# A change to a kernel

A Trainium2 kernel in Tile. Each change is traced through the code before it is run; then its result is given, and at the end why.

## The inputs

From the reference program:

~~~python
D_MODEL = 1024
BATCH = 1
SEQ = 1024
DEPTH = 1
DEC_BATCH = 8
DEC_SEQ = 8
PAST_LEN = 4096
PAGE_SIZE = 128
HEAD_DIM = 64
CONV_WIDTH = 3
A_WIDTH = D_MODEL // 4
B_HEADS = (3 * D_MODEL // 8) // HEAD_DIM
C_Q_HEADS = (3 * D_MODEL // 8) // HEAD_DIM
C_KV_HEADS = C_Q_HEADS // 3
B_WIDTH = B_HEADS * HEAD_DIM
C_WIDTH = C_Q_HEADS * HEAD_DIM
C_KV_WIDTH = C_KV_HEADS * HEAD_DIM
MIX_WIDTH = A_WIDTH + B_WIDTH + C_WIDTH
IN_WIDTH = 3 * A_WIDTH + 3 * B_WIDTH + C_WIDTH + 2 * C_KV_WIDTH
DILATIONS = ((128, 1), (512, 4), (2048, 16))
B_WINDOW_MAX = 2048
C_WINDOW = 128
BLOCK = 128
D_FF = -(-8 * D_MODEL // (3 * 256)) * 256
EPS = 1e-6
ATTN_SCALE = HEAD_DIM ** -0.5
kernel_name = "hybrid_conv_dilated_swa_decoder_step"
_drawn_inputs = setup_inputs
def setup_inputs(seed: int = 0) -> dict:
    key = jax.random.key(seed)
    ks = iter(jax.random.split(key, 32))
    nrm = lambda shape, scale=1.0: jax.random.normal(next(ks), shape, jnp.float32) * scale
    wb = min(B_WINDOW_MAX, PAST_LEN)
    wc = min(C_WINDOW, PAST_LEN)
    return {
        "x_prompt": nrm((BATCH, SEQ, D_MODEL)),
        "x_sample": nrm((DEC_BATCH, DEC_SEQ, D_MODEL)),
        "state_conv": nrm((DEPTH, DEC_BATCH, CONV_WIDTH - 1, A_WIDTH)),
        "cache_b_k": nrm((DEPTH, DEC_BATCH, wb, B_HEADS, HEAD_DIM)),
        "cache_b_v": nrm((DEPTH, DEC_BATCH, wb, B_HEADS, HEAD_DIM)),
        "cache_c_k": nrm((DEPTH, DEC_BATCH, wc, C_KV_HEADS, HEAD_DIM)),
        "cache_c_v": nrm((DEPTH, DEC_BATCH, wc, C_KV_HEADS, HEAD_DIM)),
        "c_prompt": nrm((BATCH, D_MODEL)),
        "c_sample": nrm((DEC_BATCH, D_MODEL)),
        "w_mod": nrm((DEPTH, D_MODEL, 6 * D_MODEL), 0.5 * D_MODEL ** -0.5),
        "b_mod": nrm((DEPTH, 6 * D_MODEL), 0.02),
        "norm_mix": 1.0 + nrm((DEPTH, D_MODEL), 0.02),
        "norm_ffn": 1.0 + nrm((DEPTH, D_MODEL), 0.02),
        "w_in": nrm((DEPTH, D_MODEL, IN_WIDTH), D_MODEL ** -0.5),
        "conv_w": nrm((DEPTH, CONV_WIDTH, A_WIDTH), CONV_WIDTH ** -0.5),
        "sinks": nrm((DEPTH, C_Q_HEADS)),
        "w_out": nrm((DEPTH, MIX_WIDTH, D_MODEL), MIX_WIDTH ** -0.5),
        "w_gate_up": nrm((DEPTH, D_MODEL, 2 * D_FF), D_MODEL ** -0.5),
        "w_down": nrm((DEPTH, D_FF, D_MODEL), D_FF ** -0.5),
        "norm_final": 1.0 + nrm((D_MODEL,), 0.02),
    }
def setup_inputs(seed=0):
    import zlib
    import numpy as np
    out = dict(_drawn_inputs(seed))
    spreads = {}
    factors = {'norm_ffn': 8.0, 'sinks': 8.0, 'norm_final': 2.833}
    for name, (base, spread) in spreads.items():
        noise = np.random.default_rng([zlib.crc32(name.encode()), seed]).standard_normal(out[name].shape)
        drawn = base * np.exp(spread * noise) if base else spread * noise
        out[name] = __import__('jax').numpy.asarray(drawn.astype(out[name].dtype))
    for name, factor in factors.items():
        out[name] = (out[name] * factor).astype(out[name].dtype)
    return out
~~~

## The kernel

This version passes the check below. Parts that the changes do not touch are left out, as marked.

~~~python
from contextlib import ExitStack
import numpy as np
import concourse.bass as bass
import concourse.tile as tile
from concourse import mybir
F32 = mybir.dt.float32
F32R = mybir.dt.float32r
AF = mybir.ActivationFunctionType
OP = mybir.AluOpType
PSUM = bass.MemoryType.PSUM
D = 1024
KC = 8
SEQ = 1024
NS = 64
T = SEQ + NS
DB = 8
DS = 8
WB = 2048
MRAW = 16
ORDER0 = "x0 m0 w0 x1 x2 m1 x3 x4 m2 w1 x5 x6 m3 x7 w2 m4 m5 m6 m7".split()
EARLY = 3
SHB = "toto"
SQ_AFTER = ((0,), (1,), (2,), (3,), (4,), (5,), (6,), (7,))
RSTD_AFTER = 7
RSTD_P = 0
RAWB = 5
SPB = 4
HRAW = 7
SMB = 2
PTB = 1
MODN = (1, 1, 2, 0, 1, 1, 0, 1, 1, 2, 2, 2)
MOD2 = 0
NPRE = 2
UB = 1
NEARLY = 1
SILU = True
FADD = ("gggggggg", "gggggggg", "vvvvvvvv")
FPOOL = ((1, 3, 5, 7), (1, 3, 5, 7), (2, 5, 7))
NADD = tuple("gggggggg")
NSUB = tuple("gggggggg")
NPRI = 0
MERGE = (0,) * 16
# ... lines 43 to 45 left out
DFF = 2816
NFF = DFF // 128
EPS = 1e-6
BIG = 1.0e30
GRP = ((0, 366), (366, 366), (732, 356))
NB = 10
CONV_C = ((), (), ())
CONV_B = ((), (), (0, 1))
FF_GROUPS = ((0, 4), (20, 2), (4, 4), (8, 4), (12, 4), (16, 4))
def build(nc, tc, d):
    st = tc.tile_pool
    with st(name="const", bufs=1) as cst, st(name="rows", bufs=1) as rows, \
            st(name="act", bufs=1) as actp, st(name="stream", bufs=1) as stream, \
            st(name="psum", bufs=1, space=PSUM) as psum:
        _build(nc, tc, d, cst, rows, actp, stream, psum)
def _build(nc, tc, d, cst, rows, actp, stream, psum):
    V, S, G, PE, SP = nc.vector, nc.scalar, nc.gpsimd, nc.tensor, nc.sync
    state = {"n": 0, "copies": [], "sub": SUB1, "nb": 0}
    start = ExitStack()
    stp = start.enter_context(tc.tile_pool(name="start", bufs=1))
    def ps_tile(tag):
        bufs = {"g": 3, "s": 2, "t": 2, "o": 1}[tag]
        return psum.tile([128, 512], F32, tag=tag, bufs=bufs, name="ps_" + tag)
    def row(name):
        return rows.tile([128, T], F32, tag="row", bufs=10, name=name)
    def act_tile():
        return actp.tile([128, 2, KC, 366], F32R, tag="act", bufs=3, name="act")
    def halves(raw, cols, pool, tag, bufs, sub, sp=None):
        if sp is None:
            sp = pool.tile([128, 2, 512], F32R, tag=tag, bufs=bufs, name=tag)
        S.activation(sp[:, 0, :cols], raw[:, :cols], AF.Copy)
        sub.tensor_tensor(sp[:, 1, :cols], raw[:, :cols], sp[:, 0, :cols].bitcast(F32), op=OP.subtract)
        return sp
    def load(src, cols=512, pool=None, tag="wraw", bufs=RAWB):
        raw = (pool or stream).tile([128, 512], F32, tag=tag, bufs=bufs, name=tag)
        SP.dma_start(raw[:, :cols], src)
        return raw
    def split(src, sp=None):
        state["n"] += 1
        return halves(load(src), 512, stream, "wsp", SPB, G if state["n"] % state["sub"] == 0 else V, sp)
    def next_copy(after):
        if state["copies"]:
            with tc.issue_after(after.ins):
                dst, src = state["copies"].pop(0)
                S.dma_start(dst, src)
# ... lines 91 to 102 left out
    cT = stp.tile([128, KC, 9], F32, name="cT")
    S.dma_start(cT, d["cT"])
    sel = cst.tile([128, 9], F32, name="sel")
    S.dma_start(sel, d["sel"])
    ident = cst.tile([128, 128], F32, name="ident")
# ... lines 108 to 110 left out
    def mod_load(t, pool, bufs, tag="mraw"):
        mraw[t] = [load(d["wmod"][t, q], 512, pool, tag, bufs) for q in range(4)]
    biasT = cst.tile([128, 48], F32, name="biasT")
    G.dma_start(biasT, d["bT"])
    gT = cst.tile([128, 24], F32, name="gT")
    G.dma_start(gT, d["gT"])
    convw = cst.tile([128, 2, 3], F32, name="convw")
    G.dma_start(convw, d["convw"])
    sinkB = cst.tile([128, 6], F32, name="sinkB")
    G.dma_start(sinkB, d["sinkB"])
    sinkS = cst.tile([128, 3], F32, name="sinkS")
    G.dma_start(sinkS, d["sinkS"])
    ones = cst.tile([128, 1], F32, name="ones")
# ... lines 124 to 128 left out
    MOD = cst.tile([128, 48, 9], F32, name="MOD")
    csil = cst.tile([128, KC, 32], F32, name="csil")
    V.memset(csil, 0.0)
    S.activation(csil[:, :, 0:9], cT, AF.Silu)
    smp = {}
    for n in ("kc", "vc", "qc0", "qc1", "qc2", "k0", "q0", "v0", "k1", "q1", "v1", "k2", "q2", "v2"):
        smp[n] = cst.tile([128, NS], F32, name="smp_" + n)
    mixS = cst.tile([128, 8, NS], F32, name="mixS")
    mixs = [mixS[:, i, :] for i in range(8)]
    def bc(ap):
        return ap.to_broadcast([128, DB, DS])
    def bi(ap):
        return ap.rearrange("p (b i) -> p b i", b=DB)
    def modb(blk):
        return MOD[:, blk, 1:9][:, :, None].to_broadcast([128, DB, DS])
    MOD_TILES = [(8 + 2 * k, 9 + 2 * k) for k in range(4)] + [(2 * k, 1 + 2 * k) for k in range(4)] + \
                [(16 + 2 * k, 17 + 2 * k) for k in range(4)] + \
                [(24 + k, 32 + k) for k in range(8)] + [(40 + 2 * k, 41 + 2 * k) for k in range(4)]
    def mod_tile(t, bank="g"):
        ps = ps_tile(bank)
        raws = mraw.pop(t)
        first = None
        for k in range(2):
            for q in (3, 2, 1, 0):
                with tc.issue_after(first.ins) if first is not None else ExitStack():
                    ins = PE.matmul(ps[32 * q:32 * q + 32, :256], lhsT=csil[:, 2 * q + k, :],
                                    rhs=raws[q][:, k * 256:k * 256 + 256], start=(k == 0), stop=(k == 1))
                first = first or ins
        mod_out(t, ps, 128, ps)
    def mod_out(t, ps, m, ps2):
        ev = cst.tile([128, 256], F32, tag="modev", bufs=1, name="modev")
# ... lines 160 to 163 left out
        for j, blk in enumerate(MOD_TILES[t]):
# ... lines 165 to 169 left out
            else:
                V.tensor_scalar(MOD[:, blk, :], ps2[:, 256 + j * 16:265 + j * 16], biasT[:, blk:blk + 1], None,
                                op0=OP.add)
    def mm3(ps, sp, kcs, a, n, koff=0, first=True, last=True, acol=None):
        m = len(kcs)
        for j, (wk, ak) in enumerate(kcs):
            w_hi, w_lo = sp(0, wk), sp(1, wk)
            PE.matmul(ps[:, :n], lhsT=w_hi, rhs=a(0, ak), start=first and j == 0, stop=False)
            PE.matmul(ps[:, :n], lhsT=w_hi, rhs=a(1, ak), start=False, stop=False)
            PE.matmul(ps[:, :n], lhsT=w_lo, rhs=a(0, ak), start=False, stop=last and j == m - 1)
    def wsel(sp):
        w = sp.rearrange("p h (k c) -> p h k c", c=128)
        return lambda h, k: w[:, h, k, :]
    def asel(acts, g):
        n = GRP[g][1] + (state["nb"] if acts is h and g == 2 else 0)
        return n, lambda h, k: acts[g][:, h, k, :n]
    def gemm(src, acts, gs, evac):
        pss = {g: ps_tile("g") for g in gs}
        for hf in range(2):
            w = src(hf) if callable(src) else split(src[hf])
            for g in gs:
                n, a = asel(acts, g)
                mm3(pss[g], wsel(w), [(k, hf * 4 + k) for k in range(4)], a, n, first=(hf == 0), last=(hf == 1))
                if hf:
                    ins = evac(pss[g], g)
        return ins
    def inv_rms(pool, sums, n):
        v = pool.tile([128, n], F32, tag="ir_v", bufs=2, name="ir_v")
        y = pool.tile([128, n], F32, tag="ir_y", bufs=2, name="ir_y")
        t = pool.tile([128, n], F32, tag="ir_t", bufs=2, name="ir_t")
        V.tensor_scalar(v, sums, 1.0 / D, EPS, op0=OP.mult, op1=OP.add)
        S.activation(y, v, AF.Sqrt)
        V.reciprocal(y, y)
        V.tensor_mul(t, y, y)
        V.tensor_mul(t, t, v)
        V.tensor_scalar(t, t, -0.5, 1.5, op0=OP.mult, op1=OP.add)
        V.tensor_mul(y, y, t)
        return y
    h = [act_tile() for _ in range(3)]
    wraw = {}
    def early_split(b, i):
        state["n"] += 1
        raw = wraw[b, i] = load(d["w_in"][b, i], 512, stp, "eraw", 2 * EARLY)
        return halves(raw, 512, stream, "wsp", SPB, G if state["n"] % state["sub"] == 0 else V)
# ... lines 214 to 223 left out
    acc = stp.tile([128, 1152], F32, name="acc0")
    G.memset(acc[:, T:], 1.0)
    gps = [[ps_tile("g") for _ in range(3)], [ps_tile("s"), ps_tile("s"), ps_tile("t")]]
    def square(k):
        if k == 0:
            S.activation(acc[:, :T], xr[0], AF.Square)
        else:
            sq = row("sq")
            S.activation(sq, xr[k], AF.Square)
            V.tensor_add(acc[:, :T], acc[:, :T], sq)
    def first_rstd():
# ... lines 235 to 237 left out
        rr = inv_rms(stp, pss[:, :9], 9)
        rrow = row("rrow")
        for g in range(3):
            ps = ps_tile("o")
# ... lines 242 to 248 left out
    for k in range(KC):
# ... lines 250 to 252 left out
        ts = stp.tile([128, NS], F32, tag="tsx", bufs=2, name="tsx")
        V.tensor_tensor(bi(ts), bi(r[:, SEQ:]), modb(8 + k), op=OP.mult)
        for g, (c0, n) in enumerate(GRP):
# ... lines 256 to 271 left out
    def bias_tile():
        return cst.tile([128, 9], F32, tag="bias", bufs=4, name="bias")
    def evac_norm(ps, g, r, s, b, scale=None):
        c0, n = GRP[g]
        m = min(n, SEQ - c0)
        if g == 2:
            if state["nb"]:
                S.activation(b, ps[:, n:n + 9], AF.Copy, scale=scale or 1.0)
            if scale:
                V.scalar_tensor_tensor(s, ps[:, m:n], scale, rrow[:, SEQ:], op0=OP.mult, op1=OP.mult)
            else:
                V.tensor_tensor(s, ps[:, m:n], rrow[:, SEQ:], op=OP.mult)
        return V.tensor_tensor(r[:, c0:c0 + m], ps[:, :m], rrow[:, c0:c0 + m], op=OP.mult)
    def bias_s(b):
        return b[:, 1:9][:, :, None].to_broadcast([128, DB, DS])
    def evac_plain(ps, g, r, s, b, scale=None):
        c0, n = GRP[g]
        m = min(n, SEQ - c0)
        evac_norm(ps, g, r, s, b, scale)
        return add_bias(g, r, s, b, scale)
    def add_bias(g, r, s, b, scale):
        c0, n = GRP[g]
        m = min(n, SEQ - c0)
        ins = S.activation(r[:, c0:c0 + m], r[:, c0:c0 + m], AF.Identity, bias=b[:, 0:1], scale=scale or 1.0)
        if g == 2:
            V.tensor_tensor(bi(s), bi(s), bias_s(b), op=OP.add)
        return ins
    def proj(blk, evac):
        return gemm(d["w_in"][blk], h, (2, 0, 1), evac)
# ... lines 301 to 303 left out
    def late_mod(n):
        for _ in range(min(n, len(mods))):
            t = mods.pop(0)
            mod_load(t, stream, RAWB, "wraw")
            mod_tile(t)
    def proj_plain(blk, name):
        r = prow[name] = row("p_" + name)
        b = bias_tile()
        scale = -0.125 if name[0] == "q" else None
        next_copy(proj(blk, lambda ps, g: evac_plain(ps, g, r, smp[name], b, scale)))
        late_mod(MODN[prow_n[0]])
        prow_n[0] += 1
    early = [("kc", None), ("vc", None), ("qc0", -0.125), ("qc1", -0.125)][:EARLY]
    for i, (name, scale) in enumerate(early):
        r = prow[name] = row("p_" + name)
        if i < 2:
            for g in range(3):
                evac_norm(gps[i][g], g, r, smp[name], None, scale)
        else:
            gemm(lambda hf: early_split(i, hf), h, range(3),
                 lambda ps, g: evac_norm(ps, g, r, smp[name], None, scale))
    shT = stp.tile([128, KC, 32], F32, name="shT")
# ... lines 326 to 331 left out
    c0 = GRP[2][1]
# ... lines 333 to 336 left out
    for i, (name, scale) in enumerate(early):
        ps = ps_tile(SHB[i % 4])
        first = None
        for hf in range(2):
# ... lines 341 to 345 left out
        ev = stp.tile([128, 128], F32, tag="bev", bufs=2, name="bev")
# ... lines 347 to 353 left out
    mix = [None] * 8
    def conv_steps(a):
        u, cv = row("u"), row("cv")
        mix[a] = cv
        ext = cst.tile([128, DB, 10], F32, tag="ext", bufs=1, name="ext")
# ... lines 359 to 362 left out
        def times(ps, g, t, b, y, ys):
            c0, n = GRP[g]
            m = min(n, SEQ - c0)
            evac_norm(ps, g, t, t[:, SEQ:], b)
            ins = V.scalar_tensor_tensor(y[:, c0:c0 + m], t[:, c0:c0 + m], b[:, 0:1], y[:, c0:c0 + m],
                                         op0=OP.add, op1=OP.mult)
            if g == 2:
                V.tensor_tensor(bi(t[:, SEQ:]), bi(t[:, SEQ:]), bias_s(b), op=OP.add)
                V.tensor_tensor(ys, y[:, SEQ:], t[:, SEQ:], op=OP.mult)
            return ins
# ... lines 373 to 376 left out
        V.tensor_scalar(cv[:, :SEQ], u[:, :SEQ], w[2], None, op0=OP.mult)
        V.scalar_tensor_tensor(cv[:, 1:SEQ], u[:, 0:SEQ - 1], w[1], cv[:, 1:SEQ], op0=OP.mult, op1=OP.add)
        V.scalar_tensor_tensor(cv[:, 2:SEQ], u[:, 0:SEQ - 2], w[0], cv[:, 2:SEQ], op0=OP.mult, op1=OP.add)
        cs = bi(cv[:, SEQ:])
        V.tensor_scalar(cs, ext[:, :, 2:10], w[2], None, op0=OP.mult)
# ... lines 382 to 388 left out
    def conv(*a):
        for i in a:
            for _ in convs[i]:
                pass
    with tc.tile_pool(name="attn", bufs=1) as at:
        maskB = at.tile([128, SEQ], F32, name="maskB")
        SP.dma_start(maskB, d["maskB"])
        maskC = at.tile([128, 256], F32, name="maskC")
        SP.dma_start(maskC, d["maskC"])
        def kv_stacks(kn, vn):
            kr, vr = prow[kn], prow[vn]
            KH = []
            KL = at.tile([128, SEQ], F32R, tag="KL", bufs=1, name="KL")
            for hd in range(2):
                kh = at.tile([128, SEQ], F32R, tag="KH", bufs=2, name="KH")
                o = 64 * hd
                S.activation(kh[o:o + 64, :], kr[o:o + 64, :SEQ], AF.Copy)
                G.dma_start(kh[64 - o:128 - o, :], kh[o:o + 64, :])
                G.tensor_tensor(KL[o:o + 64, :], kr[o:o + 64, :SEQ], kh[o:o + 64, :].bitcast(F32),
                                op=OP.subtract)
                KH.append(kh)
            Vt = at.tile([128, 8, 2, 2, 64], F32R, tag="V", bufs=1, name="Vt")
            for q in range(2):
                ps = ps_tile("t")
                for k in range(4):
                    PE.transpose(ps[:, k * 128:(k + 1) * 128], vr[:, (q * 4 + k) * 128:(q * 4 + k + 1) * 128],
                                 ident)
                pv = ps.rearrange("p (k h d) -> p k h d", k=4, h=2)
                S.activation(Vt[:, q * 4:q * 4 + 4, :, 0, :], pv, AF.Copy)
                V.tensor_tensor(Vt[:, q * 4:q * 4 + 4, :, 1, :], pv,
                                Vt[:, q * 4:q * 4 + 4, :, 0, :].bitcast(F32), op=OP.subtract)
            return KH, KL, Vt
        def attend(qn, stacks, mixrow, sinks=None):
# ... lines 422 to 424 left out
            for hd in range(2):
                o = 64 * hd
                for j in range(4):
                    QS = at.tile([128, 256], F32R, tag="QS", bufs=3, name="QS")
                    qsrc = qr[o:o + 64, 256 * j:256 * j + 256]
                    S.activation(QS[o:o + 64, :], qsrc, AF.Copy)
                    G.tensor_tensor(QS[64 - o:128 - o, :], qsrc, QS[o:o + 64, :].bitcast(F32),
                                    op=OP.subtract)
                    P = []
                    for qi in range(2):
                        i = 2 * j + qi
                        k0 = max(0, i - 1) if windowed else 0
                        nk = (i + 1 - k0) * 128
                        Sb = at.tile([128, 1024], F32, tag="S", bufs=3, name="Sb")
                        st = at.tile([128, 8], F32, tag="st", bufs=4, name="st")
                        if nk <= 512:
                            segs = [(0, nk)]
                        else:
                            a = (nk // 256 + 1) // 2 * 256 if nk % 512 else 512
# ... lines 444 to 466 left out
                        S.activation(Sb[:, :ne], Sb[:, :ne], AF.Exp, scale=-1.0, bias=m,
                                     accum_out=st[:, 3:4])
                        V.reciprocal(st[:, 4:5], st[:, 3:4])
                        V.tensor_scalar(Sb[:, :nk], Sb[:, :nk], st[:, 4:5], None, op0=OP.mult)
                        P.append((Sb, k0))
                    po = ps_tile("o")
                    if windowed:
                        todo = [(2 * j, (0, 1)), (2 * j + 1, (1,))]
# ... lines 475 to 481 left out
                    for ch in chunks:
# ... lines 483 to 490 left out
                        PT = at.tile([128, 2, 512], F32R, tag="PT", bufs=3, name="PT")
                        S.activation(PT[:, 0, :col], pt[:, :col], AF.Copy)
                        V.tensor_tensor(PT[:, 1, :col], pt[:, :col], PT[:, 0, :col].bitcast(F32), op=OP.subtract)
                        for kb, c0, qis in lay:
# ... lines 495 to 501 left out
                    tmp = at.tile([64, 256], F32, tag="fold", bufs=2, name="fold")
# ... lines 503 to 506 left out
        SP.dma_start(d["kc_n"], smp["kc"])
        SP.dma_start(d["vc_n"], smp["vc"])
        stacks = kv_stacks("kc", "vc")
        for j in range(3):
            if 2 + j >= EARLY:
                proj_plain(2 + j, f"qc{j}")
            mix[5 + j] = prow[f"qc{j}"]
            attend(f"qc{j}", stacks, mix[5 + j], [sinkB[:, j:j + 1], sinkB[:, 3 + j:4 + j]])
# ... lines 515 to 526 left out
    mx, x1 = {}, {}
    def split_mix(g, dst):
        c0, n = GRP[g]
        m = min(n, SEQ - c0)
        for k in range(KC):
            S.activation(dst[:, 0, k, :m], mix[k][:, c0:c0 + m], AF.Copy)
            V.tensor_tensor(dst[:, 1, k, :m], mix[k][:, c0:c0 + m], dst[:, 0, k, :m].bitcast(F32), op=OP.subtract)
            if m < n:
                S.activation(dst[:, 0, k, m:n], mixs[k], AF.Copy)
                V.tensor_tensor(dst[:, 1, k, m:n], mixs[k], dst[:, 0, k, m:n].bitcast(F32), op=OP.subtract)
    state["sub"] = SUB2
    samp = ExitStack()
    sm = samp.enter_context(tc.tile_pool(name="samp", bufs=1))
    maskS = sm.tile([128, 1424], F32, name="maskS")
    SP.dma_start(maskS, d["maskS"])
    bm = sm.tile([128, DB], F32, name="bm")
    SP.dma_start(bm, d["bm"])
    QZ = [sm.tile([128, DB, 32], F32, name=f"QZ{i}") for i in range(2)]
    for q in QZ:
        G.memset(q, 0.0)
    px = sm.tile([128, 128], F32, name="px")
    G.memset(px, 0.0)
    vn = sm.tile([128, 4, 128], F32, name="vn")
    G.memset(vn, 0.0)
    ps = ps_tile("t")
# ... lines 552 to 554 left out
    def spread_q(name):
        state["q"] = state.get("q", 0) + 1
        Q = QZ[state["q"] % 2]
        for hd in range(2):
            o = 64 * hd
            for par in range(2):
                G.tensor_copy(Q[o:o + 64, par::2, par * 16 + hd * 8:par * 16 + hd * 8 + 8],
                              bi(smp[name])[o:o + 64, par::2])
        return Q
    def stream_in(src, w, par, new=None):
        raw = sm.tile([128, 4, 264], F32, tag="raw", bufs=HRAW, name="raw")
        SP.dma_start(raw[:, :, :w], src)
        if new is not None:
            G.tensor_copy(raw[:, :, w:w + 8], bi(smp[new])[:, par::2])
        return raw
    def scores(ps, n, Q, keys):
        for par in range(2):
            for j in range(4):
                PE.matmul(ps[32 * j:32 * j + 32, :n], lhsT=Q[:, 2 * j + par, :], rhs=keys[par][:, j, :n],
                          start=(par == 0), stop=(par == 1))
    def mins(ps, n, dst, mask, init, out):
        V.tensor_tensor_reduce(dst, ps[:, :n], mask, scale=1.0, scalar=init, op0=OP.add, op1=OP.min, accum_out=out)
    def probs(Sb, nk, st, m, sink=None):
# ... lines 578 to 586 left out
        PT = sm.tile([128, 11, 128], F32, tag="PTs", bufs=PTB, name="PTs")
        tiles = [Sb[:, k * 128:(k + 1) * 128] for k in range(nk // 128)] + [px]
# ... lines 589 to 595 left out
    def weigh(PT, st, values, nt, new, idx):
# ... lines 597 to 603 left out
        ob = sm.tile([128, 256], F32, tag="ob", bufs=1, name="ob")
# ... lines 605 to 613 left out
    def new_st():
        return sm.tile([128, 8], F32, tag="stb", bufs=2, name="stb")
    def scores_tile():
        return sm.tile([128, 1296], F32, tag="SM", bufs=SMB, name="SM")
    def sample_steps():
        kc = [stream_in(d["cck"][:, par::2], 128, par, "kc") for par in range(2)]
        vc = [stream_in(d["ccv"][:, par::2], 128, par) for par in range(2)]
        for j in range(3):
# ... lines 622 to 625 left out
            PT = probs(Sb, 128, st, st[:, 2:3], sinkS[:, j:j + 1])
            weigh(PT, st, lambda par, k: vc[par][:, :, :128], 1, 0, 5 + j)
            yield
        for p in range(3):
# ... lines 630 to 640 left out
            PT = probs(Sb, 1280, st, st[:, 2:3])
            yield
            held = {}
            def values(par, k):
                if (par, k // 2) not in held:
                    src = d["bv0"][p][:, :, k:k + 2] if k < 8 else d["bv1"][p][:, :, k - 2:k]
                    held[par, k // 2] = stream_in(src[par::2].rearrange("b p k f -> p b (k f)"), 256, par)
                return held[par, k // 2][:, :, (k % 2) * 128:(k % 2) * 128 + 128]
            weigh(PT, st, values, 10, 1 + p, 2 + p)
            yield
    def w_out(m, gs):
        c0, c1 = GRP[gs[0]][0], GRP[gs[-1]][0] + GRP[gs[-1]][1]
        x1[m] = mix[m]
        SP.dma_start(x1[m][:, c0:c1], d["xT"][m][:, c0:c1])
        gemm(d["w_out"][m], mx, gs, lambda ps, g: add_gated(m, g, ps, 16))
    tsp = cst
    def add_gated(m, g, ps, gate):
        c0, n = GRP[g]
        k = min(n, SEQ - c0)
        ins = V.scalar_tensor_tensor(x1[m][:, c0:c0 + k], ps[:, :k], MOD[:, gate + m, 0:1],
                                     x1[m][:, c0:c0 + k], op0=OP.mult, op1=OP.add)
        if g == 2:
            t = tsp.tile([128, NS], F32, tag="ts", bufs=2, name="ts")
            V.tensor_tensor(bi(t), bi(ps[:, k:n]), modb(gate + m), op=OP.mult)
            ins = V.tensor_tensor(x1[m][:, SEQ:], x1[m][:, SEQ:], t, op=OP.add)
        return ins
    scratch = {}
    def eng(c):
        return G if c == "g" else V
    def tmp():
        if "ff" in scratch:
            return scratch["ff"].tile([128, 366], F32, tag="tmp", bufs=4, name="tmp")
        scratch["i"] = i = (scratch.get("i", 0) + 1) % 13
        return scratch["free"][:, 768 + 366 * i:768 + 366 * (i + 1)]
    def acc_tile(g):
        if "ff" in scratch:
            return scratch["ff"].tile([128, 384], F32, tag="acc", bufs=2, name="acc")
        return scratch["free"][:, 384 * g:384 * g + 384]
    def rstd(g, adds):
        c0, n = GRP[g]
        acc = acc_tile(g)
        G.memset(acc[:, n:], 1.0)
        S.activation(acc[:, :n], x1[0][:, c0:c0 + n], AF.Square)
        for k in range(1, KC):
            sq = tmp()
            S.activation(sq[:, :n], x1[k][:, c0:c0 + n], AF.Square)
            eng(adds[k]).tensor_add(acc[:, :n], acc[:, :n], sq[:, :n])
        ps = ps_tile("t" if "ff" in scratch else "g")
        for t in range(3):
            PE.matmul(ps[:, t:t + 1], lhsT=acc[:, t * 128:(t + 1) * 128], rhs=ones, start=True, stop=True)
        y = inv_rms(cst, ps[:, :3], 3)
        r = ps_tile("s" if "ff" in scratch else "g")
        for t in range(3):
            PE.matmul(r[:, t * 128:(t + 1) * 128], lhsT=y[:, t:t + 1].to_broadcast([128, 128]), rhs=ident,
                      start=True, stop=True)
        return r
    h2 = [None] * 3
    def second_norm(g):
        c0, n = GRP[g]
        m = min(n, SEQ - c0)
        r = rstd(g, NADD)
        h2[g] = act_tile()
        for k in range(KC):
            t = tmp()
            hi, lo = h2[g][:, 0, k, :n], h2[g][:, 1, k, :n]
            shift = MOD[:, 24 + k, 0:1]
            V.scalar_tensor_tensor(t[:, :m], x1[k][:, c0:c0 + m], MOD[:, 32 + k, 0:1], r[:, :m],
                                   op0=OP.mult, op1=OP.mult)
            S.activation(hi[:, :m], t[:, :m], AF.Identity, bias=shift)
            V.scalar_tensor_tensor(lo[:, :m], t[:, :m], shift, hi[:, :m].bitcast(F32), op0=OP.add, op1=OP.subtract)
            if g == 2:
                V.tensor_tensor(t[:, m:n], x1[k][:, c0 + m:c0 + n], r[:, m:n], op=OP.mult)
                V.tensor_tensor(bi(t[:, m:n]), bi(t[:, m:n]), modb(32 + k), op=OP.mult)
                V.tensor_tensor(bi(t[:, m:n]), bi(t[:, m:n]), modb(24 + k), op=OP.add)
                S.activation(hi[:, m:n], t[:, m:n], AF.Copy)
                G.tensor_tensor(lo[:, m:n], t[:, m:n], hi[:, m:n].bitcast(F32), op=OP.subtract)
    def gate_up(f, u, hh, gs, silu=True):
        def ev_gate(ps, g):
            c0, n = GRP[g]
            if silu:
                return S.activation(u[:, c0:c0 + n], ps[:, :n], AF.Silu)
            S.activation(u[:, c0:c0 + n], ps[:, :n], AF.Tanh, scale=0.5)
            return V.scalar_tensor_tensor(u[:, c0:c0 + n], u[:, c0:c0 + n], 1.0, ps[:, :n], op0=OP.add, op1=OP.mult)
        def ev_up(ps, g):
            c0, n = GRP[g]
            if silu:
                ins = V.tensor_tensor(u[:, c0:c0 + n], u[:, c0:c0 + n], ps[:, :n], op=OP.mult)
            else:
                ins = V.scalar_tensor_tensor(u[:, c0:c0 + n], u[:, c0:c0 + n], 0.5, ps[:, :n], op0=OP.mult, op1=OP.mult)
            if hh is not None:
                split_hid(u, hh, c0, n)
            return ins
        ins = gemm(d["w_gu"][f, 0], h2, gs, ev_gate)
        if f not in copied:
            copied.add(f)
            next_copy(ins)
            next_copy(ins) if f < 8 else None
        gemm(d["w_gu"][f, 1], h2, gs, ev_up)
    copied = set()
    def split_hid(u, hh, c0, n):
        S.activation(hh[:, 0, c0:c0 + n], u[:, c0:c0 + n], AF.Copy)
        V.tensor_tensor(hh[:, 1, c0:c0 + n], u[:, c0:c0 + n], hh[:, 0, c0:c0 + n].bitcast(F32), op=OP.subtract)
    def down(w, m, g, hid):
        c0, n = GRP[g]
        ps = ps_tile("g")
        mm3(ps, w, [(k, k) for k in range(len(hid))], lambda hl, k: hid[k][:, hl, c0:c0 + n], n)
        add_gated(m, g, ps, 40)
    def down_steps(f0, hid, gs):
        if len(hid) == 4:
            for m in range(KC):
                w = wsel(split(d["w_dn"][f0 // 4, m]))
                for g in gs:
                    down(w, m, g, hid)
                yield
            return
        for q in range(4):
            w = wsel(split(d["w_dl"][q]))
            for m in range(2 * q, 2 * q + 2):
                for g in gs:
                    down(lambda hl, k: w(hl, m % 2 * 2 + k), m, g, hid)
            yield
    def down_all(f0, hid, gs):
        for _ in down_steps(f0, hid, gs):
            pass
    def ahead_steps():
# ... lines 766 to 771 left out
        scratch["free"] = actp.tile([128, 2 * KC * 366], F32, tag="act", bufs=3, name="free")
# ... lines 773 to 775 left out
        with tc.high_priority(offset=NPRI):
            second_norm(0)
        yield
        with tc.high_priority(offset=NPRI):
            second_norm(1)
        yield
        flat = act_tile().rearrange("p h k c -> p (h k c)")
        hid = [flat[:, f * 1464:f * 1464 + 1464].rearrange("p (h c) -> p h c", h=2)
               for f in range(4)]
        for f0, nf in FF_GROUPS[:NEARLY]:
# ... lines 786 to 798 left out
    FE = FF_GROUPS[NEARLY][0]
    with tc.tile_pool(name="mid", bufs=1) as mid:
        scratch["ff"] = mid
        state["sub"] = SUB3
        mx[2] = mid.tile([128, 2, KC, 366], F32R, name="mx2")
        split_mix(2, mx[2])
        for m in range(KC):
            w_out(m, (2,))
        second_norm(2)
        first = [row("u_ff") for _ in range(NPRE)]
        for f, u in enumerate(first):
            gate_up(FE + f, u, None, (0, 1))
    with tc.tile_pool(name="ffn", bufs=1) as ff:
        scratch["ff"] = ff
        def hid_tile():
            return ff.tile([128, 2, T], F32R, tag="hid", bufs=5, name="hid")
        def u_tile():
            return ff.tile([128, T], F32, tag="u", bufs=UB, name="u")
        for f0, nf in FF_GROUPS[:NEARLY]:
            hid = []
            for f in range(nf):
                hh = hid_tile()
                gate_up(f0 + f, u_tile(), hh, (2,))
                hid.append(hh)
            down_all(f0, hid, (2,))
        for f0, nf in FF_GROUPS[NEARLY:]:
            hid = []
            for f in range(f0, f0 + nf):
# ... lines 827 to 830 left out
                else:
                    u, hh = u_tile(), hid_tile()
                    gate_up(f, u, hh, range(3))
                hid.append(hh)
            if (f0, nf) != FF_GROUPS[-1]:
                down_all(f0, hid, range(3))
        flat = act_tile().rearrange("p h k c -> p (h k c)")
        ws = []
        for m in range(KC):
            sp = None if m < SPB else flat[:, (m - SPB) * 1024:(m - SPB) * 1024 + 1024].rearrange(
                "p (h c) -> p h c", h=2)
            ws.append(wsel(split(d["w_dn"][f0 // 4, m], sp=sp)))
        for g, (c0, n) in enumerate(GRP):
            for m in range(KC):
                down(ws[m], m, g, hid)
            r = rstd(g, FADD[g])
            if FPOOL[g]:
                rs = ff.tile([128, 366], F32, tag="rs", bufs=1, name="rs")
                S.activation(rs[:, :n], r[:, :n], AF.Copy)
            for k in range(KC):
                y, gain = x1[k][:, c0:c0 + n], gT[:, 16 + k:17 + k]
# ... lines 852 to 858 left out
def _w_blocks(w, cols):
    return np.stack([w[:, c].reshape(2, 4, 128, 128).transpose(0, 2, 1, 3).reshape(2, 128, 512) for c in cols])
def _c_head_cols(base):
    return [np.concatenate([base + 64 * j + np.arange(64), base + 64 * (3 + j) + np.arange(64)]) for j in range(3)]
# ... lines 863 to 890 left out
def _chunks(v, n):
    return v.reshape(n, 128).T
def _mod_blocks():
    return [(8 + 2 * k, 9 + 2 * k) for k in range(4)] + [(2 * k, 1 + 2 * k) for k in range(4)] + \
        [(16 + 2 * k, 17 + 2 * k) for k in range(4)] + \
        [(24 + k, 32 + k) for k in range(8)] + [(40 + 2 * k, 41 + 2 * k) for k in range(4)]
def kernel(**inputs):
# ... lines 898 to 901 left out
    w_in = a["w_in"][0]
# ... lines 903 to 909 left out
    w_out = a["w_out"][0][perm]
# ... lines 911 to 915 left out
    cv = a["cache_b_v"][0].reshape(8, 128, 2, 8, 3, 128).transpose(2, 4, 0, 1, 3, 5)
# ... lines 917 to 929 left out
        w_in=_w_blocks(w_in, cols),
        w_out=_w_blocks(w_out, [128 * m + ar for m in range(8)]),
# ... lines 932 to 946 left out
    for k, v in arrays.items():
        d[k] = nc.dram_tensor("in_" + k, v.shape, mybir.dt.from_np(v.dtype), kind="ExternalInput").ap()
    for k, s in outs.items():
        d[k] = nc.dram_tensor("out_" + k, s, F32, kind="ExternalOutput").ap()
# ... lines 951 to 958 left out
    def prompt(t, hds):
        return t.reshape(hds * 64, -1).T.reshape(1, 1, -1, hds, 64)
    def new(t, hds):
        return t.reshape(hds * 64, 8, 8).transpose(1, 2, 0).reshape(8, 8, hds * 64)
    def window(av, bvv, n):
        bvv = np.concatenate([bvv, n[:, None]], axis=1)
        return np.stack([av, bvv], axis=2).reshape(1, 8, 2048, 6, 64)
# ... lines 966 to 973 left out
    return tuple(np.ascontiguousarray(t) for t in res)
~~~

## The check

Each version is built for the chip and then run in the instruction-level simulator with its race detector on. The run must end, and the outputs must be finite and agree with the reference within bounds. A version can fail by a data race, a semaphore race, a deadlock, NaN or inf, wrong values, a read of memory that it has not written, or a refusal by the build. The simulator fills memory that was never written with NaN and refuses most reads of bytes that still belong to an earlier tile. Tile gives a tile its slot at its first write; tiles of one tag take their slots in the order in which the code first writes them, while other ready work may be reordered; a deadlock over slots is found when the kernel is built.

## Change 1, to the kernel above

~~~diff
--- before.py
+++ after.py
@@ -17,12 +17,26 @@
 DS = 8
 WB = 2048
 MRAW = 16
-ORDER0 = "x0 m0 w0 x1 x2 m1 x3 x4 m2 w1 x5 x6 m3 x7 w2 m4 m5 m6 m7".split()
-EARLY = 3
+ORDER0 = "x0 m0 w0 x1 x2 m1 x3 x4 m2 w1 x5 x6 m3 x7 w2 m4 m5 m6 m7".replace("w2 ", "").split()
+EARLY = 2
+ROWS = 10
+TMB = 3
+CVE = tuple("v")[0]
+MIXE = tuple("gggggggg")
+SBB = 3
+PTP = 2
+QSB = 3
+STB = 4
+NORM = tuple("vvvvvvvv")
+NORMW = tuple("vv")
+MRB = 4
+WPRI = 0
+Q0_FIRST = True
+RB = "oto"
 SHB = "toto"
 SQ_AFTER = ((0,), (1,), (2,), (3,), (4,), (5,), (6,), (7,))
 RSTD_AFTER = 7
-RSTD_P = 0
+RSTD_P = 500
 RAWB = 5
 SPB = 4
 HRAW = 7
@@ -31,7 +45,6 @@
 MODN = (1, 1, 2, 0, 1, 1, 0, 1, 1, 2, 2, 2)
 MOD2 = 0
 NPRE = 2
-UB = 1
 NEARLY = 1
 SILU = True
 FADD = ("gggggggg", "gggggggg", "vvvvvvvv")
@@ -51,6 +64,7 @@
 NB = 10
 CONV_C = ((), (), ())
 CONV_B = ((), (), (0, 1))
+LAST = ((0, 416), (416, 416), (832, 256))
 FF_GROUPS = ((0, 4), (20, 2), (4, 4), (8, 4), (12, 4), (16, 4))
 def build(nc, tc, d):
     st = tc.tile_pool
@@ -63,11 +77,13 @@
     state = {"n": 0, "copies": [], "sub": SUB1, "nb": 0}
     start = ExitStack()
     stp = start.enter_context(tc.tile_pool(name="start", bufs=1))
+    def eng(c):
+        return G if c == "g" else V
     def ps_tile(tag):
         bufs = {"g": 3, "s": 2, "t": 2, "o": 1}[tag]
         return psum.tile([128, 512], F32, tag=tag, bufs=bufs, name="ps_" + tag)
     def row(name):
-        return rows.tile([128, T], F32, tag="row", bufs=10, name=name)
+        return rows.tile([128, T], F32, tag="row", bufs=ROWS, name=name)
     def act_tile():
         return actp.tile([128, 2, KC, 366], F32R, tag="act", bufs=3, name="act")
     def halves(raw, cols, pool, tag, bufs, sub, sp=None):
@@ -82,7 +98,9 @@
         return raw
     def split(src, sp=None):
         state["n"] += 1
-        return halves(load(src), 512, stream, "wsp", SPB, G if state["n"] % state["sub"] == 0 else V, sp)
+        raw = load(src)
+        with tc.high_priority(offset=WPRI):
+            return halves(raw, 512, stream, "wsp", SPB, G if state["n"] % state["sub"] == 0 else V, sp)
     def next_copy(after):
         if state["copies"]:
             with tc.issue_after(after.ins):
@@ -238,7 +256,7 @@
         rr = inv_rms(stp, pss[:, :9], 9)
         rrow = row("rrow")
         for g in range(3):
-            ps = ps_tile("o")
+            ps = ps_tile(RB[g])
             for t in range(3):
                 PE.matmul(ps[:, t * 128:(t + 1) * 128],
                           lhsT=rr[:, 3 * g + t:3 * g + t + 1].to_broadcast([128, 128]), rhs=ident,
@@ -296,8 +314,8 @@
         if g == 2:
             V.tensor_tensor(bi(s), bi(s), bias_s(b), op=OP.add)
         return ins
-    def proj(blk, evac):
-        return gemm(d["w_in"][blk], h, (2, 0, 1), evac)
+    def proj(blk, evac, gs=(2, 0, 1)):
+        return gemm(d["w_in"][blk], h, gs, evac)
     prow = {}
     prow_n = [0]
     mods = list(range(8, 24))
@@ -310,18 +328,20 @@
         r = prow[name] = row("p_" + name)
         b = bias_tile()
         scale = -0.125 if name[0] == "q" else None
+        if blk == 2:
+            proj(blk, lambda ps, g: evac_norm(ps, g, r, smp[name], b, scale), range(3))
+            for g in range(3):
+                ins = add_bias(g, r, smp[name], b, scale)
+            next_copy(ins)
+            return
         next_copy(proj(blk, lambda ps, g: evac_plain(ps, g, r, smp[name], b, scale)))
         late_mod(MODN[prow_n[0]])
         prow_n[0] += 1
-    early = [("kc", None), ("vc", None), ("qc0", -0.125), ("qc1", -0.125)][:EARLY]
+    early = [("kc", None), ("vc", None)]
     for i, (name, scale) in enumerate(early):
         r = prow[name] = row("p_" + name)
-        if i < 2:
-            for g in range(3):
-                evac_norm(gps[i][g], g, r, smp[name], None, scale)
-        else:
-            gemm(lambda hf: early_split(i, hf), h, range(3),
-                 lambda ps, g: evac_norm(ps, g, r, smp[name], None, scale))
+        for g in range(3):
+            evac_norm(gps[i][g], g, r, smp[name], None, scale)
     shT = stp.tile([128, KC, 32], F32, name="shT")
     G.memset(shT, 0.0)
     for t in range(4, 8):
@@ -374,7 +394,10 @@
         yield
         V.tensor_copy(ext[:, :, 2:10], bi(u[:, SEQ:]))
         w = [convw[:, a, i:i + 1] for i in range(3)]
-        V.tensor_scalar(cv[:, :SEQ], u[:, :SEQ], w[2], None, op0=OP.mult)
+        if CVE == "s":
+            S.activation(cv[:, :SEQ], u[:, :SEQ], AF.Copy, scale=w[2])
+        else:
+            eng(CVE).tensor_scalar(cv[:, :SEQ], u[:, :SEQ], w[2], None, op0=OP.mult)
         V.scalar_tensor_tensor(cv[:, 1:SEQ], u[:, 0:SEQ - 1], w[1], cv[:, 1:SEQ], op0=OP.mult, op1=OP.add)
         V.scalar_tensor_tensor(cv[:, 2:SEQ], u[:, 0:SEQ - 2], w[0], cv[:, 2:SEQ], op0=OP.mult, op1=OP.add)
         cs = bi(cv[:, SEQ:])
@@ -425,7 +448,7 @@
             for hd in range(2):
                 o = 64 * hd
                 for j in range(4):
-                    QS = at.tile([128, 256], F32R, tag="QS", bufs=3, name="QS")
+                    QS = at.tile([128, 256], F32R, tag="QS", bufs=QSB, name="QS")
                     qsrc = qr[o:o + 64, 256 * j:256 * j + 256]
                     S.activation(QS[o:o + 64, :], qsrc, AF.Copy)
                     G.tensor_tensor(QS[64 - o:128 - o, :], qsrc, QS[o:o + 64, :].bitcast(F32),
@@ -435,8 +458,8 @@
                         i = 2 * j + qi
                         k0 = max(0, i - 1) if windowed else 0
                         nk = (i + 1 - k0) * 128
-                        Sb = at.tile([128, 1024], F32, tag="S", bufs=3, name="Sb")
-                        st = at.tile([128, 8], F32, tag="st", bufs=4, name="st")
+                        Sb = at.tile([128, 1024], F32, tag="S", bufs=SBB, name="Sb")
+                        st = at.tile([128, 8], F32, tag="st", bufs=STB, name="st")
                         if nk <= 512:
                             segs = [(0, nk)]
                         else:
@@ -467,7 +490,11 @@
                         S.activation(Sb[:, :ne], Sb[:, :ne], AF.Exp, scale=-1.0, bias=m,
                                      accum_out=st[:, 3:4])
                         V.reciprocal(st[:, 4:5], st[:, 3:4])
-                        V.tensor_scalar(Sb[:, :nk], Sb[:, :nk], st[:, 4:5], None, op0=OP.mult)
+                        e = NORM[i] if not windowed else NORMW[qi]
+                        if e == "s":
+                            S.activation(Sb[:, :nk], Sb[:, :nk], AF.Copy, scale=st[:, 4:5])
+                        else:
+                            eng(e).tensor_scalar(Sb[:, :nk], Sb[:, :nk], st[:, 4:5], None, op0=OP.mult)
                         P.append((Sb, k0))
                     po = ps_tile("o")
                     if windowed:
@@ -488,7 +515,7 @@
                                 Sb, k0 = P[qi]
                                 PE.transpose(pt[:, col:col + 128], Sb[:, (kb - k0) * 128:(kb - k0 + 1) * 128], ident)
                                 col += 128
-                        PT = at.tile([128, 2, 512], F32R, tag="PT", bufs=3, name="PT")
+                        PT = at.tile([128, 2, 512], F32R, tag="PT", bufs=PTP, name="PT")
                         S.activation(PT[:, 0, :col], pt[:, :col], AF.Copy)
                         V.tensor_tensor(PT[:, 1, :col], pt[:, :col], PT[:, 0, :col].bitcast(F32), op=OP.subtract)
                         for kb, c0, qis in lay:
@@ -506,9 +533,11 @@
         SP.dma_start(d["cv_p"], prow["vc"][:, SEQ - 128:SEQ])
         SP.dma_start(d["kc_n"], smp["kc"])
         SP.dma_start(d["vc_n"], smp["vc"])
+        if Q0_FIRST:
+            proj_plain(2, "qc0")
         stacks = kv_stacks("kc", "vc")
         for j in range(3):
-            if 2 + j >= EARLY:
+            if j or not Q0_FIRST:
                 proj_plain(2 + j, f"qc{j}")
             mix[5 + j] = prow[f"qc{j}"]
             attend(f"qc{j}", stacks, mix[5 + j], [sinkB[:, j:j + 1], sinkB[:, 3 + j:4 + j]])
@@ -530,7 +559,8 @@
         m = min(n, SEQ - c0)
         for k in range(KC):
             S.activation(dst[:, 0, k, :m], mix[k][:, c0:c0 + m], AF.Copy)
-            V.tensor_tensor(dst[:, 1, k, :m], mix[k][:, c0:c0 + m], dst[:, 0, k, :m].bitcast(F32), op=OP.subtract)
+            eng(MIXE[k]).tensor_tensor(dst[:, 1, k, :m], mix[k][:, c0:c0 + m], dst[:, 0, k, :m].bitcast(F32),
+                                       op=OP.subtract)
             if m < n:
                 S.activation(dst[:, 0, k, m:n], mixs[k], AF.Copy)
                 V.tensor_tensor(dst[:, 1, k, m:n], mixs[k], dst[:, 0, k, m:n].bitcast(F32), op=OP.subtract)
@@ -652,53 +682,53 @@
         c0, c1 = GRP[gs[0]][0], GRP[gs[-1]][0] + GRP[gs[-1]][1]
         x1[m] = mix[m]
         SP.dma_start(x1[m][:, c0:c1], d["xT"][m][:, c0:c1])
-        gemm(d["w_out"][m], mx, gs, lambda ps, g: add_gated(m, g, ps, 16))
+        gemm(d["w_out"][m], mx, gs, lambda ps, g: add_gated(m, GRP[g], ps, 16))
     tsp = cst
-    def add_gated(m, g, ps, gate):
-        c0, n = GRP[g]
+    def add_gated(m, rng, ps, gate):
+        c0, n = rng
         k = min(n, SEQ - c0)
         ins = V.scalar_tensor_tensor(x1[m][:, c0:c0 + k], ps[:, :k], MOD[:, gate + m, 0:1],
                                      x1[m][:, c0:c0 + k], op0=OP.mult, op1=OP.add)
-        if g == 2:
+        if k < n:
             t = tsp.tile([128, NS], F32, tag="ts", bufs=2, name="ts")
             V.tensor_tensor(bi(t), bi(ps[:, k:n]), modb(gate + m), op=OP.mult)
             ins = V.tensor_tensor(x1[m][:, SEQ:], x1[m][:, SEQ:], t, op=OP.add)
         return ins
     scratch = {}
-    def eng(c):
-        return G if c == "g" else V
     def tmp():
         if "ff" in scratch:
-            return scratch["ff"].tile([128, 366], F32, tag="tmp", bufs=4, name="tmp")
+            return scratch["ff"].tile([128, 416], F32, tag="tmp", bufs=TMB, name="tmp")
         scratch["i"] = i = (scratch.get("i", 0) + 1) % 13
         return scratch["free"][:, 768 + 366 * i:768 + 366 * (i + 1)]
     def acc_tile(g):
         if "ff" in scratch:
             return scratch["ff"].tile([128, 384], F32, tag="acc", bufs=2, name="acc")
         return scratch["free"][:, 384 * g:384 * g + 384]
-    def rstd(g, adds):
-        c0, n = GRP[g]
-        acc = acc_tile(g)
-        G.memset(acc[:, n:], 1.0)
+    def rstd(rng, adds, acc):
+        c0, n = rng
+        nt = (n + 127) // 128
+        if n < nt * 128:
+            G.memset(acc[:, n:nt * 128], 1.0)
         S.activation(acc[:, :n], x1[0][:, c0:c0 + n], AF.Square)
         for k in range(1, KC):
             sq = tmp()
             S.activation(sq[:, :n], x1[k][:, c0:c0 + n], AF.Square)
             eng(adds[k]).tensor_add(acc[:, :n], acc[:, :n], sq[:, :n])
         ps = ps_tile("t" if "ff" in scratch else "g")
-        for t in range(3):
+        for t in range(nt):
             PE.matmul(ps[:, t:t + 1], lhsT=acc[:, t * 128:(t + 1) * 128], rhs=ones, start=True, stop=True)
-        y = inv_rms(cst, ps[:, :3], 3)
+        y = inv_rms(cst, ps[:, :nt], nt)
         r = ps_tile("s" if "ff" in scratch else "g")
-        for t in range(3):
+        for t in range(nt):
             PE.matmul(r[:, t * 128:(t + 1) * 128], lhsT=y[:, t:t + 1].to_broadcast([128, 128]), rhs=ident,
                       start=True, stop=True)
         return r
     h2 = [None] * 3
-    def second_norm(g):
+    def second_rstd(g):
+        return rstd(GRP[g], NADD, acc_tile(g))
+    def second_norm(g, r):
         c0, n = GRP[g]
         m = min(n, SEQ - c0)
-        r = rstd(g, NADD)
         h2[g] = act_tile()
         for k in range(KC):
             t = tmp()
@@ -740,24 +770,24 @@
     def split_hid(u, hh, c0, n):
         S.activation(hh[:, 0, c0:c0 + n], u[:, c0:c0 + n], AF.Copy)
         V.tensor_tensor(hh[:, 1, c0:c0 + n], u[:, c0:c0 + n], hh[:, 0, c0:c0 + n].bitcast(F32), op=OP.subtract)
-    def down(w, m, g, hid):
-        c0, n = GRP[g]
+    def down(w, m, rng, hid):
+        c0, n = rng
         ps = ps_tile("g")
         mm3(ps, w, [(k, k) for k in range(len(hid))], lambda hl, k: hid[k][:, hl, c0:c0 + n], n)
-        add_gated(m, g, ps, 40)
+        add_gated(m, rng, ps, 40)
     def down_steps(f0, hid, gs):
         if len(hid) == 4:
             for m in range(KC):
                 w = wsel(split(d["w_dn"][f0 // 4, m]))
                 for g in gs:
-                    down(w, m, g, hid)
+                    down(w, m, GRP[g], hid)
                 yield
             return
         for q in range(4):
             w = wsel(split(d["w_dl"][q]))
             for m in range(2 * q, 2 * q + 2):
                 for g in gs:
-                    down(lambda hl, k: w(hl, m % 2 * 2 + k), m, g, hid)
+                    down(lambda hl, k: w(hl, m % 2 * 2 + k), m, GRP[g], hid)
             yield
     def down_all(f0, hid, gs):
         for _ in down_steps(f0, hid, gs):
@@ -773,11 +803,10 @@
         for m in range(KC):
             w_out(m, (0, 1))
             yield
-        with tc.high_priority(offset=NPRI):
-            second_norm(0)
+        r = [second_rstd(g) for g in range(2)]
         yield
-        with tc.high_priority(offset=NPRI):
-            second_norm(1)
+        for g in range(2):
+            second_norm(g, r[g])
         yield
         flat = act_tile().rearrange("p h k c -> p (h k c)")
         hid = [flat[:, f * 1464:f * 1464 + 1464].rearrange("p (h c) -> p h c", h=2)
@@ -804,7 +833,7 @@
         split_mix(2, mx[2])
         for m in range(KC):
             w_out(m, (2,))
-        second_norm(2)
+        second_norm(2, second_rstd(2))
         first = [row("u_ff") for _ in range(NPRE)]
         for f, u in enumerate(first):
             gate_up(FE + f, u, None, (0, 1))
@@ -812,13 +841,11 @@
         scratch["ff"] = ff
         def hid_tile():
             return ff.tile([128, 2, T], F32R, tag="hid", bufs=5, name="hid")
-        def u_tile():
-            return ff.tile([128, T], F32, tag="u", bufs=UB, name="u")
         for f0, nf in FF_GROUPS[:NEARLY]:
             hid = []
             for f in range(nf):
                 hh = hid_tile()
-                gate_up(f0 + f, u_tile(), hh, (2,))
+                gate_up(f0 + f, row("u"), hh, (2,))
                 hid.append(hh)
             down_all(f0, hid, (2,))
         for f0, nf in FF_GROUPS[NEARLY:]:
@@ -829,7 +856,7 @@
                     split_hid(u, hh, 0, GRP[2][0])
                     gate_up(f, u, hh, (2,))
                 else:
-                    u, hh = u_tile(), hid_tile()
+                    u, hh = row("u"), hid_tile()
                     gate_up(f, u, hh, range(3))
                 hid.append(hh)
             if (f0, nf) != FF_GROUPS[-1]:
@@ -840,12 +867,12 @@
             sp = None if m < SPB else flat[:, (m - SPB) * 1024:(m - SPB) * 1024 + 1024].rearrange(
                 "p (h c) -> p h c", h=2)
             ws.append(wsel(split(d["w_dn"][f0 // 4, m], sp=sp)))
-        for g, (c0, n) in enumerate(GRP):
+        for g, (c0, n) in enumerate(LAST):
             for m in range(KC):
-                down(ws[m], m, g, hid)
-            r = rstd(g, FADD[g])
+                down(ws[m], m, (c0, n), hid)
+            r = rstd((c0, n), FADD[g], ff.tile([128, 512], F32, tag="lacc", bufs=1, name="lacc"))
             if FPOOL[g]:
-                rs = ff.tile([128, 366], F32, tag="rs", bufs=1, name="rs")
+                rs = ff.tile([128, 416], F32, tag="rs", bufs=1, name="rs")
                 S.activation(rs[:, :n], r[:, :n], AF.Copy)
             for k in range(KC):
                 y, gain = x1[k][:, c0:c0 + n], gT[:, 16 + k:17 + k]
~~~

### Trace

1. The hunks, in order.
   - Constants: `ORDER0` loses "w2", `EARLY = 2`, `ROWS = 10`, `TMB = 3`, `PTP = 2`, `RB = "oto"`, `RSTD_P = 500`; `UB` goes and `LAST` arrives.
   - `eng` moves to the top of `_build`. `row` takes `ROWS`. `split` loads outside `high_priority(offset=WPRI)`.
   - `first_rstd`: PSUM tag per group from `RB`.
   - `proj` gets `gs`. `proj_plain` gets a branch for block 2. The early loop keeps only kc and vc.
   - Conv, softmax scaling and `split_mix` get selectable engines. `PT` goes from 3 slots to 2.
   - `proj_plain(2, "qc0")` runs before `kv_stacks`.
   - `add_gated`, `rstd` and `down` take a range. `second_norm` is separated from `second_rstd`.
   - `tmp` becomes 416 wide. `u_tile` (tag "u" of pool `ffn`) is replaced by `row("u")` (tag "row").
   - The last loop runs over `LAST` with `lacc` and a wider `rs`.

2. Early loads. `load(..., stp, "eraw", 2 * EARLY)` now has 4 slots, which covers two blocks of two halves each. `gps[i]` exists for i = 0 and 1, and those are the only trips left. `early_split` stays defined, and its caller with i = 2 is gone. `wraw[2, …]` thus has no remaining reader among the printed lines. The loop that consumes `ORDER0` is left out.

3. `RB`. The three tiles have tags "o", "t", "o". `gps` holds three "g", two "s" and one "t" bank, so the second "t" bank is outside it. The rest of `first_rstd` is partly left out. Each printed broadcast matmul uses `start=True, stop=True`, so no accumulation group is shared.

4. `proj_plain(2, "qc0")`. Could `add_bias` read `b` before it is written? `gemm` takes gs = range(3) and evacuates g = 0, 1, 2. In `evac_norm`, g = 2 writes `S.activation(b, ps[:, n:n + 9], AF.Copy, scale=scale or 1.0)` when `state["nb"]` is set. Only afterwards does `for g in range(3): ins = add_bias(...)` read `b[:, 0:1]` and `b[:, 1:9]`. The matmul width is 356 + 10 = 366 at g = 2, within one bank. The early return skips `late_mod`, and formerly no `proj_plain` call was made for qc0, so the `MODN` index is unchanged. Later, `if j or not Q0_FIRST` skips j = 0, so qc0 is projected once.

5. Engine choices. `CVE`, `NORM` and `NORMW` all select "v", the engine used before. `MIXE` puts the low half of `split_mix` on GpSimd: `mix[k]`, `dst[:, 0]` and `dst[:, 1]` are all SBUF tiles, so the Trainium skill's rule that GpSimd cannot touch PSUM is respected. `NORM[i]` has i from 0 to 7 and eight entries.

6. `rstd` with `LAST`.
   - Trip 0: n = 416, nt = 4; columns 416 to 511 of `lacc` are set to 1.0, and four 128-column matmuls fill 512 columns of one bank.
   - Trip 1 has the same shape.
   - Trip 2: c0 = 832, n = 256, nt = 2, no memset needed; `k = min(256, 192) = 192`, so `k < n` handles 64 sample columns.
   - `tmp` at 416 and `rs` at 416 hold the widest trip.
   - The early calls with n = 366 and 356 give nt = 3 and fill 384 columns.
   - The output code after `gain` is left out.

7. `second_rstd` for both groups before either norm. The two results are two "g" banks, and "g" has three: statistics 0, result 0, statistics 1, then result 1 reuses statistics 0's bank after `inv_rms` has read it. In `scratch["free"]`, accumulators occupy 0–767 and temporaries 768 to 768 + 366·13 = 5526, below 5856. What other work lies between the yields is left out, so nothing is claimed about it.

8. Space in the later pools. `tmp` shrinks from 4·366·4 = 5856 to 3·416·4 = 4992 bytes. In `ffn`, the 4352 bytes of `u` go and `lacc` adds 2048. Growth is not a concern.

9. `row("u")`. Which of the ten "row" slots is free when it is first written? `x1[m] = mix[m]` keeps eight [128, T] tiles. Printed lines show `mix[a] = cv` from `row("cv")` and `mix[5 + j] = prow[...]` from `row("p_" + name)`. The three at indices 2–4 are set in lines 515–526, which are left out. They must outlive pool `attn`, since `split_mix` reads them after it closes, and `x1[m][:, SEQ:]` needs T columns. The row family is the only printed T-wide tile that does both. All eight stay live to the final `down` and output loop.

10. The other two slots. `first = [row("u_ff") for _ in range(NPRE)]` takes two more, and `gate_up(FE + f, u, None, (0, 1))` writes columns 0 to 731 for f = 20 and 21. With 8 + 2 = 10, the tag is full. Their last use is in the second `ffn` loop: `split_hid(u, hh, 0, GRP[2][0])` and `gate_up(f, u, hh, (2,))`, for group (20, 2).

11. The first `ffn` loop comes earlier in the code. For group (0, 4) at f = 0 it calls `gate_up(f0 + f, row("u"), hh, (2,))`. The silu evacuation into `u[:, 732:1088]` is the first write, so it asks for an eleventh row. Could it wait until the `u_ff` rows are released, with the later loop running ahead?

12. Following that escape. Releasing a `u_ff` row needs `split_hid` for f = 20 to write its `hid_tile()`. Tag "hid" has five slots, but its tiles are first written in code order: those of f = 0, 1, 2, 3 precede f = 20. The tile of f = 0 is first written by `split_hid(u, hh, c0, n)`, which reads the very `row("u")` that has no slot. So:
   - `row("u")` for f = 0 waits for a `u_ff` release;
   - the `u_ff` release waits for the hid tile of f = 20;
   - that tile waits for the hid tile of f = 0;
   - that tile waits for `row("u")`.

   The circle is closed whatever else is reordered.

13. A second link points the same way. `gate_up(20, u, hh, (2,))` takes "g" banks after those of f = 0 to 3 and the group's `down_all`, and those cannot all be evacuated without `row("u")`. In the version before, `u_tile` drew on tag "u" of `ffn`, with a slot of its own, so no "row" was requested there.

14. Weighing. Steps 2 to 8 leave no fault in the printed code. Steps 9 to 13 give a slot cycle that does not depend on timing: ten rows, eight held by `x1`, two by `u_ff`, and an eleventh requested before either can be given back. The residual doubt is only where `mix[2]` to `mix[4]` live and the hidden condition around `first`. The expected outcome is a deadlock reported when the kernel is built, before any simulated value exists.

Verdict before the run: it deadlocks (chance of passing: 6 in 100).

### Result

The version deadlocked.

~~~text
DeadlockException: Deadlock detected!
Tile lacc_13648 (needed by I-13649, InstMemset from kernel.py::711) is waiting for a slot of tag 'lacc' (without tag= or offset=, a tile's tag is its name) of pool 'ffn' (bufs=1); all of that tag's slots are held by lacc_13470.
Tile u_8292 (needed by I-8328, InstActivation from kernel.py::751) is waiting for a slot of tag 'row' of pool 'rows' (bufs=10); all of that tag's slots are held by cv_4602, cv_4902, p_q0_2165, p_q1_2994, p_q2_3823, p_qc0_695, p_qc1_1138, p_qc2_1580, u_ff_8035, u_ff_8036.
Tile ps_g_8405 (needed by I-8411, InstMatmult from kernel.py::195) is waiting for a slot of tag 'g' of pool 'psum' (bufs=3); all of that tag's slots are held by ps_g_8293, ps_g_8329, ps_g_8369.
Tile wsp_8484 (needed by I-8485, InstActivation from kernel.py::92) is waiting for a slot of tag 'wsp' (without tag= or offset=, a tile's tag is its name) of pool 'stream' (bufs=4); all of that tag's slots are held by wsp_8408, wsp_8425, wsp_8448, wsp_8465.
Tile wraw_8575 (needed by I-8576, InstDMACopy from kernel.py::97) is waiting for a slot of tag 'wraw' (without tag= or offset=, a tile's tag is its name) of pool 'stream' (bufs=5); all of that tag's slots are held by wraw_8482, wraw_8499, wraw_8522, wraw_8539, wraw_8558.
If the tiles on a line above must be live at the same time, raise bufs= for their tag or give some of them another tag.
  line 978, in kernel: with tile.TileContext(nc, schedule_with_timeline_sim=True) as tc:
~~~

## Trying a fix

Steps 9 to 13 found it: `u_8292` is the eleventh row, and the ten holders listed are eight mix rows plus `u_ff_8035` and `u_ff_8036`. The repair must give the first `ffn` loop its own slot; the second loop's `row("u")` can inherit the `u_ff` slots.

~~~diff
--- before.py
+++ after.py
@@ -846,5 +846,5 @@
             for f in range(nf):
                 hh = hid_tile()
-                gate_up(f0 + f, row("u"), hh, (2,))
+                gate_up(f0 + f, ff.tile([128, T], F32, tag="u", bufs=1, name="u"), hh, (2,))
                 hid.append(hh)
             down_all(f0, hid, (2,))
~~~

The first loop no longer asks for a row, so group (20, 2) releases both `u_ff` slots before f = 4 requests one. The `lacc`, `g`, `wsp` and `wraw` waits look downstream. In `ffn` the added 4352 bytes are outweighed by the old `acc` tag, 3072 bytes, no longer drawn there, and smaller `tmp`: 56576 printed bytes against 58264 before. The left-out output code and any wrong values hidden by the deadlock remain the risk. Chance of passing: 86 in 100.

The patched version passed the check.

The pass confirms that a slot outside tag 'row' for the first loop breaks the cycle, though it was not run on a chip. The patch cures the fault for the check. It gives up part of the move to rows. The "must" was too strict: `ROWS = 11` would also break this cycle, if the memory has room for one more row. That group (20, 2) releases both `u_ff` slots rests in part on lines 827 to 830, which are left out; the pass fits it. "outweighed" is wrong: 3072 plus `tmp`'s 864 is 3936, under 4352. The totals hold because the old 58264 already included a 4352-byte `u`.

## Why change 1 failed

The deciding rule comes from the check's statement on slots: a tile gets its slot at its first write, and tiles of one tag are first written in code order. Waiting therefore helps only if a holder's last use does not itself depend on the waiting tile. Before the change, tag "u" of pool `ffn` protected these lines, since its one slot passed from each `u` to the next without touching a row.

The 'lacc', 'g', 'wsp' and 'wraw' lines were consequences: the patched version passes with those counts unchanged.

On a chip. The build stops while the instructions are being ordered, so no program exists and nothing reaches a chip.

The trace in hindsight. Steps 9 to 12 decided it. The message settles the doubt of step 9, where `mix[2]` to `mix[4]` rested on left-out lines: `p_q0`, `p_q1` and `p_q2` are in the list. It also settles step 14's doubt about the hidden condition around `first`, since both `u_ff` tiles still hold their slots. Step 13's "g" link fits the three held `ps_g` tiles. The `hid` link of step 12 is not in the message; it follows from the code order. The pass of the patched version bears out steps 3, 6 and 7, for the check, where they left parts open on unprinted lines.

To carry over. When a change moves a tile from its own tag to a shared one, count the tiles of the shared tag that are still live at the new tile's first write. If they fill `bufs`, check whether at least one of them can be released without waiting, directly or through other tags, for the new tile's first write.
